# A change to a kernel

A Trainium2 kernel in Tile for eight cores. Each change is traced through the code before it is run; then its result is given, and at the end why.

## The inputs

From the reference program:

~~~python
D_MODEL = 1024
BATCH = 1
SEQ = 512
DEPTH = 1
NSA_WIDTH = D_MODEL // 2
POOL_WIDTH = D_MODEL // 4
SGU_WIDTH = D_MODEL // 4
MIX_WIDTH = NSA_WIDTH + POOL_WIDTH + SGU_WIDTH
NSA_HEADS = 8
NSA_KV_GROUPS = 2
HEADS_PER_GROUP = NSA_HEADS // NSA_KV_GROUPS
HEAD_DIM = NSA_WIDTH // NSA_HEADS
KV_WIDTH = NSA_KV_GROUPS * HEAD_DIM
GATE_WIDTH = NSA_HEADS * 3
CMP_STRIDE = 16
CMP_LEN = 2 * CMP_STRIDE
CMP_HIDDEN = 2 * HEAD_DIM
SEL_BLOCK = 64
SEL_TOPK = 16
N_LOCAL_SEL = 2
SEL_RATIO = SEL_BLOCK // CMP_STRIDE
SEL_AGG = (1.0, 2.0, 2.0, 2.0, 1.0)
FORCE_SCORE = 1e9
WINDOW = 512
Q_BLOCK = 128
REL_BUCKETS = 32
REL_MAX_DIST = 1024
POOL_WINDOWS = (2, 4, 8, 16)
POOL_GROUPS = len(POOL_WINDOWS)
POOL_CH = POOL_WIDTH // POOL_GROUPS
SGU_GROUPS = 4
SGU_CH = SGU_WIDTH // SGU_GROUPS
SGU_CHUNK = 128
IN_WIDTHS = (NSA_WIDTH, KV_WIDTH, KV_WIDTH, KV_WIDTH, KV_WIDTH, KV_WIDTH, KV_WIDTH,
             GATE_WIDTH, POOL_WIDTH, SGU_WIDTH, SGU_WIDTH)
MEM_LEN = 256
def setup_float32(seed: int = 0) -> dict:
    key = jax.random.key(0)
    ks = iter(jax.random.split(key, 40))
    def nrm(shape, scale):
        return jax.random.normal(next(ks), shape, F32) * scale
    def gain(shape):
        return 1.0 + 0.1 * jax.random.normal(next(ks), shape, F32)
    L, D, H2 = DEPTH, D_MODEL, 2 * FFN_HIDDEN
    return {
        'x': nrm((BATCH, SEQ, D), 1.0),
        'mem': nrm((BATCH, MEM_LEN, D), 1.0),
        'rel_bias': nrm((REL_BUCKETS, NSA_HEADS), 0.2),
        'mix_norm_pre': gain((L, D)),
        'mix_norm_post': gain((L, D)),
        'w_in': nrm((L, D, IN_WIDTH), D ** -0.5),
        'cmp_pos': nrm((L, 2, CMP_LEN, HEAD_DIM), 0.1),
        'cmp_w1': nrm((L, 2, CMP_LEN, HEAD_DIM, CMP_HIDDEN), (CMP_LEN * HEAD_DIM) ** -0.5),
        'cmp_b1': nrm((L, 2, CMP_HIDDEN), 0.01),
        'cmp_w2': nrm((L, 2, CMP_HIDDEN, HEAD_DIM), CMP_HIDDEN ** -0.5),
        'cmp_b2': nrm((L, 2, HEAD_DIM), 0.01),
        'pool_w': nrm((L, POOL_GROUPS, POOL_CH, POOL_CH), POOL_CH ** -0.5),
        'pool_scale': gain((L, POOL_WIDTH)),
        'sgu_norm_g': gain((L, SGU_WIDTH)),
        'sgu_norm_b': nrm((L, SGU_WIDTH), 0.01),
        'sgu_w': nrm((L, SGU_GROUPS, SGU_CHUNK, SGU_CHUNK), SGU_CHUNK ** -0.5),
        'sgu_b': gain((L, SGU_GROUPS, SGU_CHUNK)),
        'w_out': nrm((L, MIX_WIDTH, D), MIX_WIDTH ** -0.5),
        'mem_norm_pre': gain((L, D)),
        'mem_norm_kv': gain((L, D)),
        'mem_norm_post': gain((L, D)),
        'w_mq': nrm((L, D, D), D ** -0.5),
        'w_mk': nrm((L, D, D), D ** -0.5),
        'w_mv': nrm((L, D, D), D ** -0.5),
        'w_mo': nrm((L, D, D), D ** -0.5),
        'ffn_norm_pre': gain((L, D)),
        'ffn_norm_post': gain((L, D)),
        'w_up': nrm((L, D, H2), D ** -0.5),
        'conv_w': nrm((L, CONV_WIDTH, H2), CONV_WIDTH ** -0.5),
        'conv_b': nrm((L, H2), 0.01),
        'w_down': nrm((L, FFN_HIDDEN, D), FFN_HIDDEN ** -0.5),
    }
def setup_float32(seed=0):
    import zlib
    import numpy as np
    out = dict(_drawn_inputs(seed))
    spreads = {}
    factors = {'cmp_b1': 23.272, 'cmp_b2': 8.0, 'sgu_norm_b': 8.0, 'conv_b': 8.0}
    for name, (base, spread) in spreads.items():
        noise = np.random.default_rng([zlib.crc32(name.encode()), seed]).standard_normal(out[name].shape)
        drawn = base * np.exp(spread * noise) if base else spread * noise
        out[name] = __import__('jax').numpy.asarray(drawn.astype(out[name].dtype))
    for name, factor in factors.items():
        out[name] = (out[name] * factor).astype(out[name].dtype)
    return out
def setup_inputs():
    return {k: jnp.asarray(v).astype(jnp.bfloat16) for k, v in setup_float32(0).items()}
~~~

## The kernel

This version passes the check below. Parts that the changes do not touch are left out, as marked.

~~~python
import numpy as np
import ml_dtypes
from concourse import mybir
import concourse.bass as bass
F32 = mybir.dt.float32
BF = mybir.dt.bfloat16
AF = mybir.ActivationFunctionType
ALU = mybir.AluOpType
AX = mybir.AxisListType
GROUPS = [list(range(8))]
NEG = -1.0e30
# ... lines 12 to 22 stand in the diff
    return {
        "rel_bias": (None, c),
        "w_mk": (None, None, c),
        "w_mv": (None, None, c),
    }
def _bf(a):
    return np.ascontiguousarray(a.astype(np.float32)).astype(ml_dtypes.bfloat16)
# ... lines 30 to 34 left out
def _consts():
    ca = np.zeros((128, 512), np.float32)
    ca[:, 0:128] = np.eye(128)
    for p in range(128):
        ca[p, 128 + p % 64] = 1.0
        ca[p, 128 + 64 + p % 64] = 1.0
    for h in range(4):
        ca[h, 256 + h * 64:256 + (h + 1) * 64] = 1.0
# ... lines 43 to 69 left out
    return _bf(ca), _bf(oh), vm, _bf(tab.reshape(8 * 128, 320))
def kernel(tc, ins, outs):
# ... lines 72 to 81 left out
    with tc.sbuf_pool(name="sb", bufs=1) as sb, \
            tc.tile_pool(name="ps", bufs=8, space=bass.MemoryType.PSUM) as psp, \
            tc.manual_schedule(engines={ET.PE, ET.Activation, ET.DVE, ET.SP, ET.Pool}):
        eb = est.enter_context(tc.sbuf_pool(name="eb", bufs=1))
        def bank(name):
            return psp.tile([128, 512], F32, tag="b", name=name)
        mm = nc.tensor.matmul
        act = nc.scalar.activation
        V = nc.vector
        G = nc.gpsimd
        paced = []
        def load(out, in_, depth=0):
            inst = nc.sync.dma_start(out=out, in_=in_)
            if depth and len(paced) >= depth:
                tc.add_manual_dep(inst.ins, paced[-depth].ins.name,
                                  mybir.DependencyInfo(mybir.DependencyClass.Sync, mybir.DependencyReason.DATA), reason="paced loads")
            if depth:
                paced.append(inst)
            return inst
        nc.scalar.preload_act_table_set("natural_log_exp_and_others")
# ... lines 102 to 107 stand in the diff
        ident = ca[:]
        cb = sb.tile([128, 384], BF, name="cb")
        pairs = cb[:, 0:128]
        esel = cb[0:4, 128:384]
        veca = sb.tile([8, 128], BF, name="veca")
        vec = sb.tile([128, 128], BF, name="vec")
        xt01 = eb.tile([128, 2, 1024], BF, tag="xs", name="xt01")
        xt = [xt01[:, i, :] for i in range(2)] + [eb.tile([128, 1024], BF, name=f"xt{i}") for i in range(2, 4)]
# ... lines 116 to 126 stand in the diff
        tab = eb.tile([128, 320], BF, name="tab")
        wP = eb.tile([128, 8, 768], BF, name="wP")
        mt = eb.tile([128, 2, 1024], BF, name="mt")
        wmk = eb.tile([128, 8, 128], BF, name="wmk")
        wmv = eb.tile([128, 8, 128], BF, name="wmv")
        wsl = eb.tile([64, 4, 128], BF, name="wsl")
        bs = sb.tile([4, 64], BF, name="bs")
        pw = sb.tile([128, 2, 64], BF, name="pw")
        sgb = eb.tile([128, 2, 256], BF, name="sgb")
        wos = sb.tile([128, 4, 1024], BF, name="wos")
        won = sb.tile([128, 4, 1024], BF, name="won")
        wmq = sb.tile([128, 8, 1024], BF, name="wmq", tag="wmq")
        wmo = sb.tile([128, 8, 1024], BF, name="wmo")
        cv = sb.tile([8, 352], BF, name="cv")
        gfin = sb.tile([128, 512], BF, name="gfin")
        mkall = sb.tile([128, 8, 256], BF, name="mkall")
        mvall = sb.tile([128, 8, 256], BF, name="mvall")
        oall = sb.tile([128, 8, 64], BF, name="oall")
# ... lines 145 to 151 stand in the diff
        load(ca[:], d_ca[:, 0:128])
        for i in range(4):
            load(xt[i][:], x[i * 128:(i + 1) * 128, :])
        def kvcols(j):
            return win[:, bass.ds(g * 64 + (512 + j * 128), 64)].rearrange("(k p) d -> p k d", p=128)
        G.memset(vec[:], 0.0)
        for n, nm in enumerate(["mix_norm_pre", "mix_norm_post", "mem_norm_pre", "mem_norm_kv", "mem_norm_post", "ffn_norm_pre"]):
            if n and n != 3:
                G.dma_start(out=vec[n * 8:(n + 1) * 8, :], in_=ins[nm][0].rearrange("(k p) -> k p", p=128))
        gkv = sb.tile([128, 8], BF, name="gkv")
        G.dma_start(out=gkv[:], in_=ins["mem_norm_kv"][0].rearrange("(p k) -> p k", k=8))
# ... lines 163 to 181 stand in the diff
            for t in range(2):
                load(mt[:, t, :], ins["mem"][0][t * 128:(t + 1) * 128, :], 4)
            for h in range(4):
                load(wP[:, h * 2:(h + 1) * 2, :], win[h * 256:(h + 1) * 256, 1304:2072].rearrange("(k p) d -> p k d", p=128), 4)
            load(tab[:], d_tab[bass.ds(pid * 128, 128), :])
            load(wmk[:], ins["w_mk"][0].rearrange("(p k) d -> p k d", p=128), 4)
            load(wmv[:], ins["w_mv"][0].rearrange("(p k) d -> p k d", p=128), 4)
            sguw = ins["sgu_w"][0].rearrange("h t s -> t h s")
            load(wsl[:, :, 0:64], sguw[bass.ds(par, 64), :, 0:64])
            load(wsl[:, :, 64:128], sguw[bass.ds(par, 64), :, bass.ds(par, 64)])
            load(bs[:], ins["sgu_b"][0][:, bass.ds(par, 64)])
            load(cv[0:6, :], ins["conv_w"][0].rearrange("e (h c) -> h e c", h=2)[:, :, bass.ds(pid * 352, 352)])
            load(cv[6:8, :], ins["conv_b"][0].rearrange("(h c) -> h c", h=2)[:, bass.ds(pid * 352, 352)])
            wout = ins["w_out"][0]
            for q in range(4):
                load(wos[:, q:q + 1, :], wout[512 + q * 128:512 + (q + 1) * 128, :].rearrange("(k p) n -> p k n", p=128), 4)
            for q in range(4):
                load(won[:, q:q + 1, :], wout[q * 128:(q + 1) * 128, :].rearrange("(k p) n -> p k n", p=128), 4)
            for q in range(8):
                load(wmq[:, q:q + 1, :], ins["w_mq"][0][q * 128:(q + 1) * 128, :].rearrange("(k p) n -> p k n", p=128), 4)
            for q in range(8):
                load(wmo[:, q:q + 1, :], ins["w_mo"][0][q * 128:(q + 1) * 128, :].rearrange("(k p) n -> p k n", p=128), 4)
# ... lines 204 to 208 left out
        def spin(n, cols=512, src=None):
            lw = warm[:, 0:128] if src is None else src
            for _ in range(n):
                mm(wb[:, 0:cols], lhsT=lw, rhs=warm[:, 0:cols], start=True, stop=True)
# ... lines 213 to 223 left out
        ss = sb.tile([128, 8], F32, name="ss")
# ... lines 225 to 227 left out
        def sumsq(src, i, on_act):
            junk = eb.tile([128, 1024], BF, tag=f"junk{int(on_act)}", name="junk")
            if on_act:
                act(junk[:], src, AF.Square, accum_out=ss[:, i:i + 1])
            else:
                V.tensor_tensor_reduce(junk[:], src, src, 1.0, 0.0, ALU.mult, ALU.add, ss[:, i:i + 1])
# ... lines 234 to 241 left out
        V.tensor_copy(rbx[0:32, :], rb0[0:32, :].to_broadcast([32, 128]))
        r1 = bank("r1")
        mm(r1[:], lhsT=rbx[:], rhs=oh[:, 0:512], start=True, stop=True)
# ... lines 245 to 247 left out
        mm(pva[:, 0:8], lhsT=veca[:], rhs=ca[0:8, 0:8], start=True, stop=True)
        V.tensor_copy(gm[:], pva[:, 0:8])
        rev = eb.tile([128, 640], BF, name="rev")
        act(rev[:, 0:512], r1[:], AF.Copy)
        act(rev[:, 512:640], r2[:, 0:128], AF.Copy)
        load(scratch[:, :], rev[:])
        load(wA[:, :, 2, :], kvcols(2))
        load(wA[:, :, 3, :], kvcols(4))
        T = sb.tile([128, 512], BF, name="T")
        sk = scratch[:, :]
        load(T[:], bass.AP(sk.tensor, 127, [[639, 128], [1, 512]]))
        loads_b()
        def fold(t, w):
            G.tensor_tensor(t, t, gm[:, 4:8].unsqueeze(2).to_broadcast([128, 4, w]), op=ALU.mult)
        sqq = sb.tile([128, 3, 64], F32, name="sqq")
        def sumsq_pool(src, i):
            sqp = eb.tile([128, 1024], F32, tag="xs", name="sqp")
            G.tensor_tensor(sqp[:], src, src, op=ALU.mult)
            for w in (512, 256, 128, 64):
                dst = sqq[:, i - 4, :] if w == 64 else sqp[:, 0:w]
                G.tensor_tensor(dst, sqp[:, 0:w], sqp[:, w:2 * w], op=ALU.add)
        fold(wA[:, 4:8, 2, :], 64)
        G.dma_start(out=cb[:], in_=d_ca[:, 128:512])
        fold(wA[:, 4:8, 3, :], 64)
        G.dma_start(out=pw[0:64, :, :], in_=ins["pool_w"][0].rearrange("(q a) c d -> a c q d", a=2)[0])
        fold(wQ[:, 4:8, :], 64)
        G.dma_start(out=pw[64:128, :, :], in_=ins["pool_w"][0].rearrange("(q a) c d -> a c q d", a=2)[1])
        G.dma_start(out=sgb[:, 0, :], in_=ins["sgu_norm_g"][0:1, :].to_broadcast([128, 256]))
# ... lines 276 to 287 stand in the diff
        pq = bank("pq")
        def proj_kq(h):
            ts = slice(h * 256, (h + 1) * 256)
            for k in range(8):
                mm(pk[:, ts], lhsT=wA[:, k, 2:4, :].rearrange("p a d -> p (a d)"), rhs=gx[:, k, ts], start=(k == 0 and h == 0), stop=(k == 7), skip_group_check=True)
        def proj_q(h):
            ts = slice(h * 256, (h + 1) * 256)
            for k in range(8):
                for a in range(2):
                    mm(pq[a * 64:(a + 1) * 64, ts], lhsT=wQ[:, k, :], rhs=gx[:, k, ts], start=(k == 0 and h == 0), stop=(k == 7), skip_group_check=True)
        for i in range(4):
            ti = slice(i * 128, (i + 1) * 128)
            for h in range(2):
                xp = bank("xp")
                for k in range(4):
                    kk = h * 4 + k
                    mm(xp[:, k * 128:(k + 1) * 128], lhsT=xt[i][:, kk * 128:(kk + 1) * 128], rhs=ident, start=(k == 0), stop=(k == 3), skip_group_check=True)
                if h == 0:
                    V.tensor_tensor(gx[:, 0:4, ti], xp[:].rearrange("p (k t) -> p k t", k=4), bc(gm[:, 0:4], 128), op=ALU.mult)
                else:
                    act(gx[:, 4:8, ti], xp[:].rearrange("p (k t) -> p k t", k=4), AF.Copy)
            if i == 1:
                sumsq(xt[0][:], 0, True)
                sumsq(xt[1][:], 1, False)
        sumsq(xt[2][:], 2, False)
        junk3 = eb.tile([128, 512], BF, name="junk3")
        junk4 = eb.tile([128, 512], BF, name="junk4")
        V.tensor_tensor_reduce(junk3[:], xt[3][:, 0:512], xt[3][:, 0:512], 1.0, 0.0, ALU.mult, ALU.add, ss[:, 3:4])
        act(junk4[:], xt[3][:, 512:1024], AF.Square, accum_out=ss[:, 7:8])
        V.tensor_tensor(ss[:, 3:4], ss[:, 3:4], ss[:, 7:8], op=ALU.add)
        spin(3)
        proj_kq(0)
# ... lines 320 to 335 stand in the diff
        proj_kq(1)
        rbp = bank("rbp")
        for i in range(4):
            mm(rbp[:, i * 128:(i + 1) * 128], lhsT=ones[:], rhs=dgs[i][:], start=(i == 0), stop=(i == 3))
# ... lines 340 to 345 stand in the diff
        V.scalar_tensor_tensor(qT[:], pq[:], 0.125, rbc[:], op0=ALU.mult, op1=ALU.mult)
        vsb = sb.tile([128, 4, 2, 2, 64], BF, name="vsb")
        gsb = sb.tile([128, 4, 3], F32, name="gsb")
        ge = sb.tile([128, 4, 3], F32, name="ge")
        ge1 = sb.tile([128, 4, 3], F32, name="ge1")
        mxs = sb.tile([128, 4, 3], F32, name="mxs")
# ... lines 352 to 354 left out
        b1 = sb.tile([128, 2], F32, name="b1")
        xh = sb.tile([128, 62], F32, name="xh")
# ... lines 357 to 362 left out
        gw = eb.tile([128, 8, 128], BF, name="gw")
# ... lines 364 to 370 left out
        dT = sb.tile([128, 2, 64], BF, name="dT")
        wsT = sb.tile([128, 4, 64], BF, name="wsT")
        vn = [sb.tile([128, 256], BF, name=f"vn{e}") for e in range(3)]
        xT = sb.tile([128, 8, 64], BF, name="xT")
        xTg = sb.tile([128, 8, 64], BF, name="xTg")
        mg = eb.tile([128, 8, 256], BF, name="mg")
        kvs = [sb.tile([128, 256], BF, name=f"kvs{e}") for e in range(2)]
        B = {}
        D = {}
        U = {}
        def unit(name):
            def reg(fn):
                U[name] = fn
                return fn
            return reg
# ... lines 386 to 398 left out
        def score_bias(i, b):
            nk = 128 * (i + 1)
            sx = D[f"sx{i}{b}"] = eb.tile([128, nk], F32, name=f"sx{i}{b}")
# ... lines 402 to 421 left out
        def pevac(i, c):
            w = len(blocks(i, c)) * 128
            pt = D[f"pt{i}{c}"] = eb.tile([128, w], BF, name=f"pt{i}{c}")
            if c == 1 or i == 0:
                V.tensor_copy(pt[:], B[f"tp{i}{c}"][:, 0:w])
            else:
                act(pt[:], B[f"tp{i}{c}"][:, 0:w], AF.Copy)
        def pvmm(lhsT, rhs, i, last=False):
# ... lines 430 to 432 left out
            mm(B["op"][:, i * 128:(i + 1) * 128], lhsT=lhsT, rhs=rhs, start=st, stop=last, skip_group_check=True)
# ... lines 434 to 436 left out
        for i in range(4):
            U[f"V{i}"] = lambda i=i: values(i)
            U[f"vs{i}"] = lambda i=i: values_out(i)
            U[f"D{i}"] = lambda i=i: diags(i)
            for b in (1, 2):
                U[f"S{i}{b}"] = lambda i=i, b=b: score(i, b)
                U[f"R{i}{b}"] = lambda i=i, b=b: score_bias(i, b)
                U[f"X{i}{b}"] = lambda i=i, b=b: score_exp(i, b)
            for c in range((2 * (i + 1) + 3) // 4):
                U[f"T{i}{c}"] = lambda i=i, c=c: ptrans(i, c)
                U[f"E{i}{c}"] = lambda i=i, c=c: pevac(i, c)
                U[f"P{i}{c}"] = lambda i=i, c=c: pval(i, c)
        U["CA"] = lambda: coef(2)
        U["CB"] = lambda: coef(0)
        for nm, ii in (("b", slice(0, 2)), ("a", slice(2, 4))):
            U["g" + nm] = lambda ii=ii: act(ge[:, ii, :], gsb[:, ii, :], AF.Exp, scale=-1.0)
            U[f"g{nm}1"] = lambda ii=ii: V.tensor_scalar(ge1[:, ii, :], ge[:, ii, :], scalar1=1.0, scalar2=None, op0=ALU.add)
        @unit("pc")
        def _():
            pc = B["pc"] = bank("pc")
            for k in range(8):
# ... lines 458 to 479 stand in the diff
            V.tensor_scalar(gt[:], gt[:], scalar1=0.044715, scalar2=1.0, op0=ALU.mult, op1=ALU.add)
            V.tensor_tensor(gt[:], gt[:], xh[:], op=ALU.mult)
        U["g3"] = lambda: act(gt[:], gt[:], AF.Exp, scale=-1.5957691216057308)
        @unit("g4")
        def _():
            V.tensor_scalar(gt[:], gt[:], scalar1=1.0, scalar2=None, op0=ALU.add)
            V.reciprocal(gt[:], gt[:])
            V.tensor_tensor(gh[:], gt[:], xh[:], op=ALU.mult)
        @unit("kc")
        def _():
            pkc = B["pkc"] = bank("pkc")
            mm(pkc[0:64, 0:31], lhsT=w2[:, 0, :], rhs=gh[:, 0:31], start=True, stop=True)
            pvc = B["pvc"] = bank("pvc")
            mm(pvc[0:31, 0:64], lhsT=gh[:, 31:62], rhs=w2[:, 1, :], start=True, stop=False)
            mm(pvc[0:31, 0:64], lhsT=ones[0:1, 0:31], rhs=b2v[:], start=False, stop=True)
        @unit("kv")
        def _():
            act(kcT[:], B["pkc"][0:64, 0:31], AF.Identity, bias=vT[0:64, 52:53])
            act(vc[:], B["pvc"][0:31, 0:64].unsqueeze(1).to_broadcast([31, 2, 64]), AF.Copy)
        @unit("sc")
        def _():
            spc = B["spc"] = bank("spc")
            for i in range(4):
                mm(spc[:, i * 32:i * 32 + 31], lhsT=qT[0:64, i * 128:(i + 1) * 128], rhs=kcT[:], start=(i == 0), stop=(i == 3), skip_group_check=True)
        @unit("cT")
        def _():
            for i in range(4):
                nn = 8 * i + 7
                j0 = 384 - 128 * i + 31
                V.tensor_tensor_reduce(sxc[:, i, 0:nn], B["spc"][:, i * 32:i * 32 + nn], T[:, j0:j0 + 16 * (nn - 1) + 1:16], -1.0, 3.0e38, ALU.add, ALU.min, mxs[:, i, 0:1])
        @unit("cX")
        def _():
            for i in range(4):
                nn = 8 * i + 7
                act(P0[:, i, 0:nn], sxc[:, i, 0:nn], AF.Exp, scale=-1.0, bias=mxs[:, i, 0:1], accum_out=sms[:, i, 0:1])
        @unit("cC")
        def _():
            V.scalar_tensor_tensor(cfs[:, :, 0:1], sms[:, :, 0:1], 1.0, ge1[:, :, 0:1], op0=ALU.max, op1=ALU.mult)
            V.reciprocal(rcs[:, :, 0:1], cfs[:, :, 0:1])
            V.tensor_mul(rcs[:, 0, 0:1], rcs[:, 0, 0:1], vm[:, 0:1])
            for i in range(4):
                dg = D[f"cdg{i}"] = eb.tile([128, 128], BF, name=f"cdg{i}")
                V.tensor_scalar(dg[:], ident, scalar1=rcs[:, i, 0:1], scalar2=None, op0=ALU.mult)
        @unit("tc")
        def _():
            tpc = B["tpc"] = bank("tpc")
            for i in range(4):
                mm(tpc[0:31, i * 128:(i + 1) * 128], lhsT=P0[:, i, 0:31], rhs=D[f"cdg{i}"][:], start=(i == 0), stop=(i == 3), skip_group_check=True)
        @unit("tE")
        def _():
            ptc = D["ptc"] = eb.tile([31, 512], BF, name="ptc")
            act(ptc[:], B["tpc"][0:31, :], AF.Copy)
        @unit("oP")
# ... lines 533 to 539 stand in the diff
            rstd(4, 5)
        @unit("dw")
        def _():
            D["dgw"] = rdiag(4)
        def xwt(hf):
            xwp = B[f"xwp{hf}"] = bank("xwp")
            for k in range(4):
                mm(xwp[:, k * 128:(k + 1) * 128], lhsT=xw[:, (hf * 4 + k) * 128:(hf * 4 + k + 1) * 128], rhs=D["dgw"][:], start=(k == 0), stop=(k == 3))
        def gwt(hf):
            V.tensor_tensor(gw[:, hf * 4:(hf + 1) * 4, :], B[f"xwp{hf}"][:].rearrange("p (k t) -> p k t", k=4), bc(gm[:, hf * 4:(hf + 1) * 4], 128), op=ALU.mult)
        def wproj(k0, k1):
# ... lines 551 to 554 left out
            for k in range(k0, k1):
                mm(pvw[:, 0:256], lhsT=gw[:, k, :], rhs=wP[:, k, 0:256], start=(k == 0), stop=False, skip_group_check=True)
                mm(pvw[:, 256:512], lhsT=gw[:, k, :], rhs=wP[:, k, 512:768], start=False, stop=(k == 7), skip_group_check=True)
                for m in range(2):
                    mm(pu[:, m * 64:(m + 1) * 64], lhsT=wP[:, k, 256 + m * 128:256 + (m + 1) * 128], rhs=gw[:, k, 64:128],
                       start=(k == 0 and m == 0), stop=(k == 7 and m == 1), skip_group_check=True)
        for h in range(2):
            U[f"xw{h}"] = lambda h=h: xwt(h)
            U[f"gw{h}"] = lambda h=h: gwt(h)
            U[f"W{h}"] = lambda h=h: wproj(h * 4, h * 4 + 4)
        @unit("gl")
        def _():
            nc.scalar.preload_act_table_set("gelu_apprx_tanh_and_others")
            act(vg[:], B["pvw"][:, 256:512], AF.Gelu_apprx_tanh)
            act(ug[:], B["pu"][:, 0:128], AF.Gelu_apprx_tanh)
        U["gz"] = lambda: nc.scalar.preload_act_table_set("natural_log_exp_and_others")
        U["pb"] = lambda: V.tensor_copy(psb[:], B["pvw"][:, 0:256])
        @unit("bn")
        def _():
            V.bn_stats(bst[:], vg[:])
            V.bn_aggr(bmv[:], bst[:])
        @unit("ln")
        def _():
            G.tensor_scalar(lnv[:, 0:1], bmv[:, 1:2], scalar1=EPS, scalar2=None, op0=ALU.add)
            G.tensor_tensor(lnv[:, 1:2], lnv[:, 0:1], mhalf[:, 0:1], op=ALU.pow)
        @unit("pd")
        def _():
            pd = B["pd"] = bank("pd")
            for gi in range(4):
                a = gi % 2
                mm(pd[a * 64:(a + 1) * 64, (gi // 2) * 64:(gi // 2 + 1) * 64], lhsT=psb[:, gi * 64:(gi + 1) * 64], rhs=tab[:, gi * 64:(gi + 1) * 64],
                   start=(gi < 2), stop=(gi >= 2), skip_group_check=True)
        U["dT"] = lambda: V.tensor_copy(dT[:].rearrange("p m t -> p (m t)"), B["pd"][:, 0:128])
        @unit("po")
        def _():
            po = B["po"] = [bank("po0"), bank("po1")]
            for gi in range(4):
                a, q = gi % 2, gi // 2
                s = slice(a * 64, a * 64 + 64)
                mm(po[a][s, q * 64:(q + 1) * 64], lhsT=pw[s, q, :], rhs=dT[s, q, :], start=(q == 0), stop=(q == 1), skip_group_check=True)
        @unit("pe")
        def _():
            for gi in range(4):
                a, q = gi % 2, gi // 2
                s = slice(a * 64, a * 64 + 64)
                act(mixT[s, q, :], B["po"][a][s, q * 64:(q + 1) * 64], AF.Copy, scale=vT[s, 48 + q:49 + q])
        @unit("ws")
        def _():
            pws = B["pws"] = bank("pws")
            for h in range(4):
                mm(pws[:, h * 64:(h + 1) * 64], lhsT=wsl[:, h, :], rhs=ca[0:64, 0:64], start=(h == 0), stop=(h == 3))
        U["wT"] = lambda: V.tensor_tensor(wsT[:], B["pws"][:, 0:256].rearrange("p (h t) -> p h t", h=4), tab[:, 256:320].unsqueeze(1).to_broadcast([128, 4, 64]), op=ALU.mult)
        @unit("vn")
        def _():
            V.tensor_scalar(vn[0][:], vg[:], scalar1=bmv[:, 0:1], scalar2=lnv[:, 1:2], op0=ALU.subtract, op1=ALU.mult)
            V.tensor_tensor(vn[1][:], vn[0][:], sgb[:, 0, :], op=ALU.mult)
            V.tensor_tensor(vn[2][:], vn[1][:], sgb[:, 1, :], op=ALU.add)
        @unit("pm")
        def _():
            pm = B["pm"] = bank("pm")
            for q in range(2):
                mm(pm[:, q * 64:(q + 1) * 64], lhsT=esel[:, q * 128:(q + 1) * 128], rhs=bs[:], start=(q == 0), stop=False, skip_group_check=True)
            for h in range(4):
                a, q = h % 2, h // 2
                mm(pm[a * 64:(a + 1) * 64, q * 64:(q + 1) * 64], lhsT=vn[2][:, h * 64:(h + 1) * 64], rhs=wsT[:, h, :], start=False, stop=True, skip_group_check=True)
        U["mS"] = lambda: V.tensor_tensor(mixT[:, 2:4, :].rearrange("p m t -> p (m t)"), B["pm"][:, 0:128], ug[:], op=ALU.mult)
        @unit("xo")
        def _():
            xop = B["xop"] = bank("xop")
            for k in range(8):
                mm(xop[:, k * 64:(k + 1) * 64], lhsT=xw[64:128, k * 128:(k + 1) * 128], rhs=ca[64:128, 64:128], start=(k == 0), stop=(k == 7))
        @unit("xT")
        def _():
            act(xT[:].rearrange("p k t -> p (k t)"), B["xop"][:], AF.Copy)
        U["xg"] = lambda: G.tensor_tensor(xTg[:], xT[:], bc(G_MEM, 64), op=ALU.mult)
        @unit("mr")
        def _():
            G.tensor_scalar(lnt[:, 5:7], ss[:, 5:7], scalar1=1.0 / 1024, scalar2=EPS, op0=ALU.mult, op1=ALU.add)
            G.tensor_tensor(rs[:, 5:7], lnt[:, 5:7], mhalf[:], op=ALU.pow)
        @unit("md")
        def _():
            D["mdg"] = [sb.tile([128, 128], BF, name=f"dg{i}") for i in (5, 6)]
            for i in range(2):
                G.tensor_scalar(D["mdg"][i][:], ident, scalar1=rs[:, 5 + i:6 + i], scalar2=None, op0=ALU.mult)
        @unit("mb")
        def _():
            pb = B["mb"] = bank("mb")
            for t in range(2):
                mm(pb[:, t * 128:(t + 1) * 128], lhsT=ones[:], rhs=D["mdg"][t][:], start=(t == 0), stop=(t == 1))
        mrb = sb.tile([128, 256], F32, name="mrb")
        U["mE"] = lambda: act(mrb[:], B["mb"][:, 0:256], AF.Copy)
        def mtrans(q):
            mp = B[f"mp{q}"] = bank("mp")
            for kk in range(2):
                for t in range(2):
                    k = q * 2 + kk
                    mm(mp[:, kk * 256 + t * 128:kk * 256 + (t + 1) * 128], lhsT=mt[:, t, k:1024:8], rhs=ident,
                       start=(kk == 0 and t == 0), stop=(kk == 1 and t == 1), skip_group_check=True)
        def mevac(q):
# ... lines 654 to 656 left out
            else:
                for kk in range(2):
                    act(mg[:, q * 2 + kk, :], mp[:, kk * 256:(kk + 1) * 256], AF.Copy, scale=G_KV[:, q * 2 + kk:q * 2 + kk + 1])
        for q in range(4):
            U[f"mp{q}"] = lambda q=q: mtrans(q)
            U[f"mg{q}"] = lambda q=q: mevac(q)
        @unit("kk")
        def _():
            pkv = B["pkv"] = bank("pkv")
            for k in range(8):
                mm(pkv[:, 0:256], lhsT=wmk[:, k, :], rhs=mg[:, k, :], start=(k == 0), stop=(k == 7))
        @unit("kq")
        def _():
            pv = B["pmv"] = bank("pmv")
# ... lines 671 to 678 stand in the diff
            @unit("ag")
            def _():
                cc.remote_dma_broadcast_einops(oall[:], osb[:], remote_sem=sem[1], rearrange="R p (S f) -> S p R f")
            @unit("ks")
            def _():
                for t in range(2):
                    act(kvs[1][:, t * 128:(t + 1) * 128], B["pmv"][:, t * 128:(t + 1) * 128], AF.Copy, scale=rs[:, 5 + t:6 + t])
            @unit("kt")
            def _():
                cc.remote_dma_broadcast_einops(mvall[:], kvs[1][:], remote_sem=sem[9], repeat="R p f -> S p R f")
            @unit("kA")
            def _():
                V.tensor_tensor(kvs[0][:], B["pkv"][:, 0:256], mrb[:], op=ALU.mult)
            @unit("kg")
            def _():
                cc.remote_dma_broadcast_einops(mkall[:], kvs[0][:], remote_sem=sem[0], repeat="R p f -> S p R f")
            @unit("y0")
            def _():
                yp = B["yp"] = bank("yp")
                for k in range(4):
                    for m in range(8):
                        mm(yp[:, m * 64:(m + 1) * 64], lhsT=wos[:, k, m * 128:(m + 1) * 128], rhs=mixT[:, k, :], start=(k == 0 and m == 0), stop=False, skip_group_check=True)
            @unit("y1")
            def _():
                cc.wait_inc(sem[1], 16, acquire=[oall[:]])
                omx = sb.tile([128, 4, 64], BF, name="omx")
                for a in range(2):
                    s = slice(a * 64, a * 64 + 64)
                    V.tensor_copy(omx[s, :, :], oall[s, a::2, :])
                for r in range(4):
                    for m in range(8):
                        mm(B["yp"][:, m * 64:(m + 1) * 64], lhsT=won[:, r, m * 128:(m + 1) * 128], rhs=omx[:, r, :], start=False, stop=(r == 3 and m == 7), skip_group_check=True)
            res1 = {}
            for nm in ("u1", "u2", "v1", "x1g"):
                res1[nm] = sb.tile([128, 8, 64], BF, name=nm)
            u1, u2, v1, x1g = [res1[nm] for nm in ("u1", "u2", "v1", "x1g")]
# ... lines 715 to 722 left out
            def _():
                sp = B["n1"] = bank("n1")
                for m in range(8):
                    mm(sp[:, 0:64], lhsT=ones[:], rhs=sq1[:, m * 64:(m + 1) * 64], start=(m == 0), stop=(m == 7))
            @unit("r1")
            def _():
                act(n1l[:], B["n1"][:, 0:64], AF.Ln, scale=1.0 / 1024, bias=epst[:, 0:1])
                act(r1t[:], n1l[:], AF.Exp, scale=-0.5)
            U["u1"] = lambda: V.tensor_tensor(u1[:], yv(), bc(gpg[:], 64), op=ALU.mult)
            U["u2"] = lambda: V.tensor_tensor(u2[:], yv(), bc(G_POST, 64), op=ALU.mult)
            @unit("vx")
            def _():
                for h in range(2):
                    hs = slice(h * 4, h * 4 + 4)
                    V.tensor_tensor(v1[:, hs, :], u1[:, hs, :], r1t[:].unsqueeze(1).to_broadcast([128, 4, 64]), op=ALU.mult)
                    V.tensor_tensor(x1g[:, hs, :], v1[:, hs, :], xTg[:, hs, :], op=ALU.add)
            V.tensor_mul(gpg[:], G_POST, G_MEM)
            for name in ORDER:
                if name[0] == 'Z':
                    spin(int(name[1:]))
                else:
                    U[name]()
# ... lines 745 to 747 left out
            for q in range(4):
                for half in range(2):
                    load(wup[:, q * 2:(q + 1) * 2, half, :], ins["w_up"][0][q * 256:(q + 1) * 256, bass.ds(pid * 352 + half * 2816, 352)].rearrange("(k p) n -> p k n", p=128), 4)
            wd = [late.tile([128, 8, 1024], BF, name=f"wd{j}") for j in range(2)] + [sb.tile([96, 8, 1024], BF, name="wd2", tag="wmq")]
            def load_wd(j, r0, r1, after=None):
                n = 128 if j < 2 else 96
                src = ins["w_down"][0].rearrange("(r q) n -> q r n", q=352)
                for r in range(r0, r1):
                    inst = load(wd[j][:, r:r + 1, :], src[j * 128:j * 128 + n, r:r + 1, :], 4 if j < 2 else 5)
                    if after is not None and r == r0:
                        tc.add_manual_dep(inst.ins, after.ins.name,
                                          mybir.DependencyInfo(mybir.DependencyClass.Sync, mybir.DependencyReason.DATA), reason="behind the gather")
            load_wd(0, 0, 3)
            def fbc(r, n=8):
                return r.unsqueeze(1).to_broadcast([128, n, 64])
            def v3(t):
                return t.rearrange("p (k t) -> p k t", k=8)
            def res(name):
                return late.tile([128, 8, 64], BF, name=name)
            v2 = res("v2")
# ... lines 768 to 777 stand in the diff
            G.tensor_tensor(x1gf[:], x1[:], bc(G_FFN, 64), op=ALU.mult)
            sq2 = late.tile([128, 512], BF, name="sq2")
            act(sq2[:], x1[:].rearrange("p k t -> p (k t)"), AF.Square)
            spin(5)
            qps = [bank(f"qp{q}") for q in range(2)]
            def qproj(q, k0, k1):
                for k in range(k0, k1):
                    for m in range(4):
                        mm(qps[q][:, m * 64:(m + 1) * 64], lhsT=wmq[:, k, (q * 4 + m) * 128:(q * 4 + m + 1) * 128], rhs=x1g[:, k, :],
                           start=(k == 0 and m == 0), stop=(k == 7 and m == 3), skip_group_check=True)
# ... lines 788 to 796 left out
            def mscores(q):
                sp2 = bank(f"sp2{q}")
                sps.append(sp2)
                for kk in range(2):
                    for a in range(2):
                        mm(sp2[a * 64:(a + 1) * 64, 0:256], lhsT=qm[q][:, a * 2 + kk, :], rhs=mkall[:, q * 4 + a * 2 + kk, :],
                           start=(kk == 0), stop=(kk == 1), skip_group_check=True)
            cc.wait_inc(sem[0], 16, acquire=[mkall[:]])
            cc.wait_inc(sem[9], 16, acquire=[mvall[:]])
# ... lines 806 to 900 left out
            for h in range(2):
                hg = V.tensor_tensor(h3[h][:], x2g[:, h * 4:(h + 1) * 4, :], fbc(r4t[:], 4), op=ALU.mult)
                cc.remote_dma_broadcast_einops(h3all[h][:], h3[h][:], remote_sem=sem[2 + h], repeat="R p k f -> S p R k f")
# ... lines 904 to 911 left out
            for h in range(2):
                cc.wait_inc(sem[2 + h], 16, acquire=[h3all[h][:]])
# ... lines 914 to 939 left out
            def conv(j):
# ... lines 941 to 956 left out
                cc.remote_dma_broadcast_einops(actall[j][:], t[:], remote_sem=sem[4 + j], rearrange="R p (S f) -> S p R f")
            def down(j):
                cc.wait_inc(sem[4 + j], 16, acquire=[actall[j][:]])
# ... lines 960 to 980 left out
            for q in range(2):
# ... lines 982 to 984 left out
                cc.remote_dma_broadcast_einops(fin[q][:], x3[:], remote_sem=sem[7 + q], repeat="R p f -> S p R f")
            for q in range(2):
                cc.wait_inc(sem[7 + q], 16, acquire=[fin[q][:]])
# ... lines 988 to 992 left out
~~~

## The check

Each version is built for the chip and then run in the instruction-level simulator with its race detector on. The run must end, and the outputs must be finite and agree with the reference within bounds. A version can fail by a data race, a semaphore race, a deadlock, NaN or inf, wrong values, a read of memory that it has not written, or a refusal by the build. The simulator fills memory that was never written with NaN and refuses most reads of bytes that still belong to an earlier tile. Tile gives a tile its slot at its first write; tiles of one tag take their slots in the order in which the code first writes them, while other ready work may be reordered; a deadlock over slots is found when the kernel is built.

## Change 1, to the kernel above

~~~diff
--- before.py
+++ after.py
@@ -12,11 +12,12 @@
 EPS = 1e-6
 WINS = (2, 4, 8, 16)
 ORDER = (
-    "pc S31 kvc S21 S02 S32 R31 S22 HK R02 X31 sr R32 sx R22 X32 R21 S01 X21 bx S12 dw R01 g1 Z2 xw1 g2 "
-    "R12 g3 gw1 X12 Z1 V3 X02 g4 V2 vs3 V1 vs2 kc xw0 ga vs1 S11 V0 gw0 X22 mp1 R11 X01 W0 ga1 CA X11 kv "
-    "D2 mg1 D3 T21 sc T20 E21 vs0 W1 cT gb E20 gb1 CB cX D1 D0 T10 T00 P20 E10 E00 P21 ws gl cC T31 P10 "
-    "T30 E31 Z1 tc E30 pb P31 tE bn P30 wT P00 oP pd mp2 oE ln mp3 xo dT mg3 ms ag mp0 vn po xT mg2 pe Z2 "
-    "pm xg mS gz mg0 Z1 y0 mr kk md y1 mb u1 q1 mE Z2 n1 kq kA r1 kg vx ks u2 kt "
+    "pp pc sx S22 kvc S31 dw R31 Z1 HK xw1 hE R22 xw0 X31 hg S32 gw1 V1 X22 R32 S11 S21 vs1 p0 R11 S02 "
+    "S12 V2 X32 R21 S01 R02 V0 X11 gw0 X21 hr Z1 W0 X02 bx vs2 R01 g1 R12 X01 V3 g2 W1 g3 vs3 g4 ga p1 "
+    "X12 ga1 CA kc kv D3 vs0 pb Z2 sc T31 cT gb D2 cX E31 Z2 T21 E21 Z1 P31 gb1 gl CB P21 T20 D0 D1 Z1 "
+    "T00 cC T10 T30 E20 E10 Z1 P20 bn E30 tc E00 P10 ln tE ms P30 P00 oP pd oE dT ag vn Z3 po mp0 pe ws "
+    "mp1 wT mp3 mg1 mr pm mp2 gz mS xo mg2 md y0 gs mg0 xT mg3 mb xg y1 mE kk q1 u1 n1 kq kA r1 kg vx ks "
+    "kt u2 gf "
 ).split()
 def input_shard_spec():
     c = ("core_a", "core_b", "hbm")
@@ -102,6 +103,10 @@
         pid = nc.sync.partition_id()
         g = pid // 4
         par = (pid % 2) * 64
+        lq = (pid % 4) * 8
+        vpid = nc.vector.partition_id()
+        vlq = (vpid % 4) * 8
+        vg4 = (vpid // 4) * 4
         win = ins["w_in"][0]
         x = ins["x"][0]
         ca = sb.tile([128, 128], BF, name="ca")
@@ -116,11 +121,11 @@
         wA = eb.tile([128, 8, 4, 64], BF, name="wA")
         wV = eb.tile([128, 8, 131], BF, name="wV")
         wQ = eb.tile([128, 8, 64], BF, name="wQ")
-        w1 = eb.tile([128, 32, 128], BF, name="w1")
+        w1 = eb.tile([128, 8, 128], BF, name="w1")
         rb0 = sb.tile([33, 1], BF, name="rb0")
         oh = eb.tile([33, 640], BF, name="oh")
         vm = sb.tile([128, 4], F32, name="vm")
-        pos = sb.tile([32, 2, 64], BF, name="pos")
+        pos = sb.tile([8, 2, 64], BF, name="pos")
         w2 = sb.tile([128, 2, 64], BF, name="w2")
         b2v = sb.tile([1, 64], BF, name="b2v")
         xw = eb.tile([128, 1024], BF, name="xw")
@@ -145,7 +150,8 @@
         h3all = [sb.tile([128, 8, 4, 64], BF, name=f"h3all{h}") for h in range(2)]
         actall = [sb.tile([128 if j < 2 else 96, 8, 64], BF, name=f"actall{j}") for j in range(3)]
         fin = [sb.tile([128, 8, 256], BF, name=f"fin{j}") for j in range(2)]
-        rx = [mkall, mvall, oall, *h3all, *actall, *fin]
+        hall = sb.tile([128, 8, 64], BF, name="hall")
+        rx = [hall, mkall, mvall, oall, *h3all, *actall, *fin]
         nc.scalar.dma_start(out=rb0[0:32, :], in_=ins["rel_bias"][:, :])
         nc.scalar.dma_start(out=oh[:], in_=d_oh[:, :])
         nc.scalar.dma_start(out=veca[:], in_=ins["mix_norm_pre"][0].rearrange("(k p) -> k p", p=128))
@@ -163,19 +169,18 @@
         G.dma_start(out=vec[48:50, :], in_=ins["pool_scale"][0].rearrange("(k p) -> k p", p=128))
         G.dma_start(out=vec[50:52, :], in_=ins["cmp_b1"][0])
         G.dma_start(out=vec[52:53, 0:64], in_=ins["cmp_b2"][0, 0:1, :])
-        G.dma_start(out=pos[:], in_=ins["cmp_pos"][0].rearrange("a l d -> l a d"))
         G.dma_start(out=w2[:], in_=ins["cmp_w2"][0].rearrange("a h d -> h a d"))
         G.dma_start(out=b2v[:], in_=ins["cmp_b2"][0, 1:2, :])
         G.dma_start(out=vm[:], in_=d_vm[:, :])
         def loads_b():
             load(wQ[:], win[:, bass.ds(pid * 64, 64)].rearrange("(k p) d -> p k d", p=128))
+            load(pos[:], ins["cmp_pos"][0].rearrange("a l d -> l a d")[bass.ds(lq, 8)])
             load(wA[:, :, 0, :], kvcols(0))
             load(wA[:, :, 1, :], kvcols(1))
             load(xw[64:128, :], x[bass.ds(pid * 64, 64), :], 4)
             load(xw[0:64, :], x[bass.ds(((pid + 7) % 8) * 64, 64), :], 4)
-            for h in range(2):
-                for a in range(2):
-                    load(w1[a * 64:(a + 1) * 64, h * 16:(h + 1) * 16, :], ins["cmp_w1"][0, a, h * 16:(h + 1) * 16].rearrange("l d h -> d l h"), 4)
+            for a in range(2):
+                load(w1[a * 64:(a + 1) * 64, :, :], ins["cmp_w1"][0, a, bass.ds(lq, 8)].rearrange("l d h -> d l h"), 4)
             for n, j in enumerate([3, 5]):
                 load(wV[:, :, n * 64:(n + 1) * 64], kvcols(j))
             load(wV[:, :, 128:131], win[:, bass.ds(pid * 3 + 1280, 3)].rearrange("(k p) d -> p k d", p=128))
@@ -276,12 +281,7 @@
         fold(wA[:, 4:8, 0, :], 64)
         G.dma_start(out=sgb[:, 1, :], in_=ins["sgu_norm_b"][0:1, :].to_broadcast([128, 256]))
         fold(wA[:, 4:8, 1, :], 64)
-        sumsq_pool(xw[:], 4)
         fold(wV[:, 4:8, :], 131)
-        for t in range(2):
-            sumsq_pool(mt[:, t, :], 5 + t)
-        for a in range(2):
-            G.dma_start(out=gfin[a * 64:(a + 1) * 64, :], in_=ins["ffn_norm_post"][0:1, a * 512:(a + 1) * 512].to_broadcast([64, 512]))
         spin(1)
         gx = eb.tile([128, 8, 512], BF, name="gx")
         pk = bank("pk")
@@ -320,16 +320,11 @@
         proj_q(0)
         pvv = bank("pvv")
         mm(pvv[:, 0:64], lhsT=vec[0:64, :], rhs=ca[0:64, 0:64], start=True, stop=True)
-        pp = bank("pp")
-        mm(pp[:, 0:32], lhsT=pos[:].rearrange("l a d -> l (a d)"), rhs=ca[0:32, 0:32], start=True, stop=True)
         rstd(0, 4)
         dgs = [rdiag(i) for i in range(4)]
         vT = sb.tile([128, 64], F32, name="vT")
         G_POST, G_MEM, G_KV, G_MPOST, G_FFN = [vT[:, n * 8:(n + 1) * 8] for n in range(1, 6)]
-        kvc = [eb.tile([128, 528 - e * 16], BF, name=f"kvc{e}") for e in range(2)]
         V.tensor_copy(vT[:], pvv[:, 0:64])
-        V.tensor_copy(kvc[0][:, 0:16], pp[:, 0:16])
-        V.tensor_copy(kvc[1][:, 0:16], pp[:, 16:32])
         gkvf = sb.tile([128, 8], F32, name="gkvf")
         V.tensor_copy(gkvf[:], gkv[:])
         G_KV = gkvf[:]
@@ -340,6 +335,8 @@
         proj_q(1)
         rbc = eb.tile([128, 512], F32, name="rbc")
         act(rbc[:], rbp[:], AF.Copy)
+        sumsq(xw[:], 4, True)
+        kvc = eb.tile([128, 504], BF, name="kvc")
         kT = sb.tile([128, 512], BF, name="kT")
         qT = sb.tile([128, 512], BF, name="qT")
         V.tensor_mul(kT[:], pk[:], rbc[:])
@@ -458,22 +455,27 @@
                 mm(pc[:], lhsT=wA[:, k, 0:2, :].rearrange("p a d -> p (a d)"), rhs=gx[:, k, :], start=(k == 0), stop=(k == 7))
         @unit("kvc")
         def _():
-            V.tensor_mul(kvc[0][:, 16:528], B["pc"][:], rbc[:])
-            act(kvc[1][:, 16:512], kvc[0][:, 32:528], AF.Copy)
+            V.tensor_copy(kvc[:, 0:8], B["pp"][:, 0:8])
+            V.tensor_mul(kvc[:, 16:504], B["pc"][:, bass.ds(vlq, 488)], rbc[:, bass.ds(vlq, 488)])
+        @unit("pp")
+        def _():
+            pp = B["pp"] = bank("pp")
+            mm(pp[:, 0:8], lhsT=pos[:].rearrange("l a d -> l (a d)"), rhs=ca[0:8, 0:8], start=True, stop=True)
+        hq = sb.tile([128, 64], BF, name="hq")
+        hs = sb.tile([128, 64], F32, name="hs")
         @unit("HK")
         def _():
-            hh = B["hh"] = (bank("hk"), bank("hv"))
-            for l, a in [(l, a) for l in range(16) for a in range(2)] + [(l, a) for a in range(2) for l in range(16, 32)]:
-                s = slice(a * 64, a * 64 + 64)
-                if (l, a) == (16, 1):
-                    spin(3)
-                mm(hh[a][:, 0:32], lhsT=w1[s, l, :], rhs=kvc[l // 16][s, l % 16:l % 16 + 497:16], start=(l == 0), stop=(l == 31), skip_group_check=True)
+            hh = B["hh"] = bank("hk")
+            for l in range(8):
+                for a in range(2):
+                    s = slice(a * 64, a * 64 + 64)
+                    mm(hh[:, a * 32:(a + 1) * 32], lhsT=w1[s, l, :], rhs=kvc[s, l:l + 497:16], start=(l == 0 and a == 0), stop=(l == 7), skip_group_check=True)
+        U["hE"] = lambda: act(hq[:], B["hh"][:, 0:64], AF.Copy)
         @unit("bx")
         def _():
-            hh = B["hh"]
             for a in range(2):
-                V.tensor_add(b1[:, a:a + 1], hh[a][:, 0:1], vT[:, 50 + a:51 + a])
-                V.tensor_scalar(xh[:, a * 31:(a + 1) * 31], hh[a][:, 1:32], scalar1=b1[:, a:a + 1], scalar2=None, op0=ALU.add)
+                V.tensor_add(b1[:, a:a + 1], hs[:, a * 32:a * 32 + 1], vT[:, 50 + a:51 + a])
+                V.tensor_scalar(xh[:, a * 31:(a + 1) * 31], hs[:, a * 32 + 1:a * 32 + 32], scalar1=b1[:, a:a + 1], scalar2=None, op0=ALU.add)
         U["g1"] = lambda: act(gt[:], xh[:], AF.Square)
         @unit("g2")
         def _():
@@ -533,7 +535,18 @@
         def _():
             for i in range(4):
                 pvmm(vc[:].rearrange("p a d -> p (a d)"), D["ptc"][:, i * 128:(i + 1) * 128], i, last=True)
-        U["sr"] = lambda: V.tensor_reduce(ss[:, 4:5], sqq[:, 0, :], axis=AX.X, op=ALU.add)
+        U["p0"] = lambda: sumsq_pool(mt[:, 0, :], 5)
+        U["p1"] = lambda: sumsq_pool(mt[:, 1, :], 6)
+        @unit("gf")
+        def _():
+            for a in range(2):
+                G.dma_start(out=gfin[a * 64:(a + 1) * 64, :], in_=ins["ffn_norm_post"][0:1, a * 512:(a + 1) * 512].to_broadcast([64, 512]))
+        @unit("gs")
+        def _():
+            V.tensor_mul(gsq[:], G_MPOST, G_MPOST)
+            V.tensor_mul(gfm[:], G_MPOST, G_FFN)
+        gsq = sb.tile([128, 8], F32, name="gsq")
+        gfm = sb.tile([128, 8], F32, name="gfm")
         U["ms"] = lambda: V.tensor_reduce(ss[:, 5:7], sqq[:, 1:3, :], axis=AX.X, op=ALU.add)
         @unit("sx")
         def _():
@@ -671,8 +684,15 @@
             for t in range(2):
                 for k in range(8):
                     mm(pv[:, t * 128:(t + 1) * 128], lhsT=mg[:, k, t * 128:(t + 1) * 128], rhs=wmv[:, k, :], start=(t == 0 and k == 0), stop=(k == 7), skip_group_check=True)
-        with tc.collective(replica_groups=GROUPS, shared_outs=[t[:] for t in rx], sems=10) as cc:
+        with tc.collective(replica_groups=GROUPS, shared_outs=[t[:] for t in rx], sems=11) as cc:
             sem = list(cc.sems)
+            @unit("hg")
+            def _():
+                cc.remote_dma_broadcast_einops(hall[:], hq[:], remote_sem=sem[10], repeat="R p f -> S p R f")
+            @unit("hr")
+            def _():
+                cc.wait_inc(sem[10], 16, acquire=[hall[:]])
+                V.tensor_reduce(hs[:], hall[:, bass.ds(vg4, 4), :].rearrange("p r c -> p c r"), axis=AX.X, op=ALU.add)
             @unit("oE")
             def _():
                 V.tensor_copy(osb[:], B["op"][:])
@@ -768,10 +788,6 @@
             V.tensor_tensor(v2[:], u2[:], fbc(r1t[:]), op=ALU.mult)
             x1 = res("x1")
             V.tensor_tensor(x1[:], v2[:], xT[:], op=ALU.add)
-            gsq = sb.tile([128, 8], F32, name="gsq")
-            V.tensor_mul(gsq[:], G_MPOST, G_MPOST)
-            gfm = sb.tile([128, 8], F32, name="gfm")
-            V.tensor_mul(gfm[:], G_MPOST, G_FFN)
             gq2 = late.tile([128, 8, 128], BF, name="gq2")
             G.tensor_copy(gq2[:], bc(gsq[:], 128))
             x1gf = res("x1gf")
~~~

### Trace

1. Hunks, in order.
 - ORDER: new sequence. Adds pp, hE, hg, hr, p0, p1, gs, gf; drops sr.
 - Registers: `lq` on sync; `vlq`, `vg4` on vector.
 - `w1` shrinks to [128,8,128], `pos` to [8,2,64].
 - New tile `hall` [128,8,64], added to `rx`.
 - Loads: `pos` moves into loads_b, and `w1` takes eight l values from `lq`.
 - Pool: the three `sumsq_pool` calls and the gfin DMAs leave the early stream.
 - The early `pp` bank and the two kvc tiles go. One kvc [128,504] appears, and `sumsq(xw[:], 4, True)` writes ss column 4.
 - Units kvc, pp, HK, hE, bx: HK now uses one bank `hk` instead of `hk` and `hv`.
 - p0, p1, gf, gs replace inline work.
 - Collective: sems 11, with units hg and hr on sem[10].
 - Late gsq/gfm lines are removed, now in gs.

2. kvc indices. The old code fed `kvc[l // 16][s, l % 16:l % 16 + 497:16]`, so column j≥1 was token 16(j-1)+l and column 0 was pos l. The new writes are `kvc[:, 0:8]` from pp and `kvc[:, 16:504]` from `B["pc"][:, bass.ds(vlq, 488)]`. The read is `kvc[s, l:l+497:16]`.
 - l=0: columns 0, 16, ..., 496. l=3: 3, 19, ..., 499. l=7: 7, 23, ..., 503.
 - Are columns 8 to 15, which nobody writes, ever read? Every read column is 16j+l with l≤7, so they are not.
 - Column 16j+l holds token vlq+16(j-1)+l, which is the old token for global l = vlq+l.
 - Largest source column: vlq=24, 24+487 = 511, inside the 512-column bank and inside rbc.

3. Shares across cores. `lq = (pid % 4) * 8` gives 0, 8, 16, 24, so the four cores of one g cover l = 0..31 once. pos and w1 use the same slice, and pc comes from wA loaded with g. The receiver sums `hall[:, bass.ds(vg4, 4), :]`, ranks 0-3 or 4-7, which matches `g = pid // 4`. hs column 0 of each a is the full pos term, columns 1..31 are the windows, and bx adds them as before. Partials are rounded to bf16 in hq, but the sum goes into F32 hs. The values hold up arithmetically.

4. pp. `lhsT=pos[:].rearrange("l a d -> l (a d)")` is [8,128] and the rhs is `ca[0:8, 0:8]`, the identity, so the output is [128,8]. pos is loaded by sync in loads_b, before this unit. In ORDER pp and pc precede kvc, and kvc precedes HK.

5. Operands of the kvc multiply: one PSUM tensor and one SBUF tensor on the Vector engine, fp32 PSUM at an element-aligned offset held in a register. The PSUM page allows at most one PSUM tensor input, and here there is one. This is legal.

6. Semaphore. Do indices collide? The printed users are 0, 1, 2+h (2,3), 4+j (4,5,6), 7+q (7,8) and 9. sem[10] is new, and `sems=11` supplies it. hg follows hE, which writes hq from the hk bank, and hr waits for 16 as the other broadcasts do. Every core issues hg before its hr, so no cross-core cycle appears. hall is acquired by that wait and has no other local writer.

7. HK and its bank. The new loop is:
 `for l in range(8): for a in range(2): s = slice(a * 64, a * 64 + 64)`
 `mm(hh[:, a * 32:(a + 1) * 32], lhsT=w1[s, l, :], rhs=kvc[s, l:l+497:16], start=(l == 0 and a == 0), ...)`.
 First the accumulation bits: (0,0) has start, clears the bank and writes columns 0:32. (0,1) has no start, finds clear bits in columns 32:64 and overwrites. (1,0) accumulates on 0:32. At (7,1) both column ranges hold eight terms. The sums are right if the writes land in order.

8. Do the writes conflict physically? Contraction is over partitions 0-63 for a=0 and 64-127 for a=1, so the operands start at row 0 and row 64: two different row tiles of one 64-row tiling mode. Both outputs cover all 128 PSUM partitions of the one bank `hk`. The instructions alternate: (0,0) row tile 0, (0,1) row tile 64, (1,0) row tile 0, (1,1) row tile 64, ..., (7,1) row tile 64. Nothing sits between neighbours.
 The Trainium skill's PSUM page says different row tiles may not access one PSUM bank at the same time and that software must synchronise them. It measured two TensorE writes from different row tiles into one bank × quadrant raising the collision. The TensorE page says matmuls in different row groups run concurrently, with starts about 4 ns apart.

9. Does anything order them? They are on one PE queue, and queue order does not keep different row tiles from running concurrently. Tile's semaphores do not separate these TensorE writes into one tile, and queue order is stated to suffice except across row tiles. Disjoint columns 0:32 and 32:64 do not help, because the conflict is per bank × quadrant. The old code had `(bank("hk"), bank("hv"))`, one bank per a, so its alternating loop wrote different banks. The retained `po` unit likewise uses `bank("po0"), bank("po1")` for its a halves. The change removes that separation in HK. The suspicion is not closed by any printed line: there are 15 adjacent pairs, on all cores and every schedule that keeps this queue order.

10. Other printed matmuls mixing row extents: `pvc` (31-column output, K=128 then K=1) and `pm` (K=4 then K=128) have a full-array partner whose rows overlap, so they are not two disjoint row tiles of one mode. `xo` uses only rows 64:128. They do not resemble HK.

11. ss column 4 and xw. `sumsq(xw[:], 4, True)` writes ss[:, 4:5] through ACT before `sx`, which calls `rstd(4, 5)`. The removed `sr` was the old writer, so nothing dangles. xw's loads sit in loads_b, ahead.

12. sqp under tag xs. p0 and p1 allocate it after xt01's last printed readers, `sumsq(xt[0][:]...)`, `sumsq(xt[1][:]...)` and the transposes. It writes sqq columns 1 and 2. ms comes after p1 and reads `sqq[:, 1:3, :]`, both written. Column 0 no longer has a reader.

13. gs and gf. gsq and gfm are created before ORDER runs, and gs sits before the late `bc(gsq[:], 128)`. gf loads gfin at the end of ORDER, well before the final output stage. bx follows hr, and both g halves precede cC. All Exp uses printed in ORDER precede gl.

14. Bank lifetimes. pp lives only to kvc, and hk is freed by hE shortly after HK, one bank fewer than before. The score and transpose units that allocate banks are partly left out, so a full eight-bank count cannot be formed. Nothing printed shows a cycle.

15. Weighing. Indices, reduction, semaphores and moved sums all close. What remains is HK, where two row tiles alternate in one PSUM bank with no synchronisation; it is met at the first HK pair. The expected failure is a PSUM bank conflict. A pass is possible if the simulator does not treat adjacent row-tile writes as simultaneous.

Verdict before the run: it fails with a data race (chance of passing: 27 in 100).

### Result

The version failed with a data race.

~~~text
concourse.bass_interp.WorkerRaceCondition: Worker process crashed during simulation: 1 (exit code 1), 2 (exit code 1), 3 (exit code 1), 4 (exit code 1), 5 (exit code 1), 6 (exit code 1), 7 (exit code 1), 8 (exit code 1)
Worker 1 raised bass_rust.PsumBankConflict: PSUM bank conflict (core 0): PE WRITE(hk_494) and the earlier PE WRITE(hk_494) both use PSUM bank 7, partitions 0-31, and nothing orders them: the earlier instruction is PE instruction #220 and engine PE is only synchronized with PE instructions through #212. PSUM collision: two Tensor Engine matmuls from different row tiles (stationary operands at SBUF partitions 0 and 64, tiling mode 64x128) write the same PSUM bank quadrant (partitions 0-127 and 0-127) without ordering. The PE array runs different row tiles of one tiling mode concurrently; on trn2 [cut]
Prior Instruction I-495 :  PE Matmult wait:S[DVE_88]>=28 out=[dt.float32@hk_494_set:[[512, 128], [1, 32]]] in=[dt.bfloat16@kvc_414_set:[[504, 64], [16, 32]], dt.bfloat16@w1_120_set:[[1024, 64], [1, 128]]] start_tensor_calc=True stop_tensor_calc=False tile_size=(64, 128) tile_position=(0, 0) ldweights=False  layer=timed_kernel
Current Instruction I-496 :  PE Matmult out=[dt.float32@hk_494_set+32:[[512, 128], [1, 32]]] in=[dt.bfloat16@kvc_414_set+32256:[[504, 64], [16, 32]], dt.bfloat16@w1_120_set+65536:[[1024, 64], [1, 128]]] start_tensor_calc=False stop_tensor_calc=False tile_size=(64, 128) tile_position=(64, 0) ldweights=False  layer=timed_kernel
Prior Instruction Traceback:
File "kernel.py", line 764, in kernel
U[name]()
File "kernel.py", line 472, in _
mm(hh[:, a * 32:(a + 1) * 32], lhsT=w1[s, l, :], rhs=kvc[s, l:l + 497:16], start=(l == 0 and a == 0), stop=(l == 7), skip_group_check=True)
~~~

## Trying a fix

Steps 7 to 9 found this: I-495 and I-496 are the (0,0) and (0,1) matmuls, positions (0, 0) and (64, 0), both in hk_494. The message is cut after "trn2". A repair must give each row tile its own bank; regrouping would leave one unordered boundary.

~~~diff
--- before.py
+++ after.py
@@ -466,10 +466,13 @@
         @unit("HK")
         def _():
-            hh = B["hh"] = bank("hk")
+            hh = B["hh"] = (bank("hk"), bank("hv"))
             for l in range(8):
                 for a in range(2):
                     s = slice(a * 64, a * 64 + 64)
-                    mm(hh[:, a * 32:(a + 1) * 32], lhsT=w1[s, l, :], rhs=kvc[s, l:l + 497:16], start=(l == 0 and a == 0), stop=(l == 7), skip_group_check=True)
-        U["hE"] = lambda: act(hq[:], B["hh"][:, 0:64], AF.Copy)
+                    mm(hh[a][:, 0:32], lhsT=w1[s, l, :], rhs=kvc[s, l:l + 497:16], start=(l == 0), stop=(l == 7), skip_group_check=True)
+        @unit("hE")
+        def _():
+            for a in range(2):
+                act(hq[:, a * 32:(a + 1) * 32], B["hh"][a][:, 0:32], AF.Copy)
         @unit("bx")
         def _():
~~~

Each row tile now writes its own bank, starts its own sum at l == 0 and is copied to the same 32 columns of hq, so hg and bx are unchanged. The new risk is one more live bank between HK and hE. Only xw1 stands between them, and pp and pc are free after kvc, so eight slots likely suffice. A fault in the new exchange or the register offsets, hidden so far, remains possible. Chance of passing: 82 in 100.

The patched version passed the check.

The pass confirms that separate banks for the two row tiles remove the conflict, that the extra bank fits, and that the exchange and the register offsets hold in the simulator; the patched version was not run on a chip. The patch cures the fault without a wait between the two row tiles. The "must" above is too strict: a wait on the completion of one row tile's writes before the other's would also be a repair, since the rule forbids only access at the same time. It gives up the single bank and the single copy in `hE`, and keeps the split of the l range over four cores.

## Why change 1 failed

The deciding rule is on the Trainium skill's PSUM page: different row tiles may not access one PSUM bank at the same time, and software must order them. Before the change, `(bank("hk"), bank("hv"))` kept the two halves of `HK` apart.

The fault is not only the simulator's: the PSUM page reports error 1004 for such writes at 4 or more fp32 columns per matmul, and these have 32. This kernel was not run on a chip.

The trace in hindsight. Steps 7 to 9 decided it: start bits and columns came out sound, then the row tiles and the missing order.

Step 13 is false in "All Exp uses printed in ORDER precede gl": unit `r1` ends with `act(r1t[:], n1l[:], AF.Exp, scale=-0.5)` and stands after both `gl` and `gz`. It does no damage, as `gz` preloads `natural_log_exp_and_others` first. Step 10's "31-column output" for `pvc` is loose: `pvc[0:31, 0:64]` is 31 partitions by 64 columns, and the step's conclusion stands.

Step 14 left the bank count open because lines are left out; the patched version adds a bank back, and its pass settles the count for that version. The same pass settles the index, semaphore and moved-sum doubts of steps 2 to 6 and 11 to 13 in the simulator.

To carry over. When a change merges two accumulators into one PSUM bank, check the start partitions of the stationary operands: 64-row matmuls of one tiling mode from partitions 0 and 64 are different row tiles, and where they write the same quadrants neither PE queue order nor disjoint columns keeps them apart. A bank for each row tile does, and so does a wait on the first tile's completion.
